# A change to a kernel

A Trainium2 kernel in raw Bass. Each change is traced through the code before it is run; then its result is given, and at the end why.

## The inputs

From the reference program:

~~~python
D_MODEL = 1024
BATCH = 1
SEQ = 256
DEPTH = 2
GRID_W = 64
CTX_LEN = 256
HEAD_DIM = 64
ATTN_WIDTH = D_MODEL // 2
N_Q_HEADS = ATTN_WIDTH // HEAD_DIM
N_KV_HEADS = N_Q_HEADS // 4
GQA_GROUP = N_Q_HEADS // N_KV_HEADS
KV_WIDTH = N_KV_HEADS * HEAD_DIM
POOL_WINDOWS = (2, 4, 8, 16)
N_POOL_GROUPS = len(POOL_WINDOWS)
POOL_WIDTH = D_MODEL // 4
POOL_GROUP = POOL_WIDTH // N_POOL_GROUPS
N_FOURIER_GROUPS = 4
FOURIER_WIDTH = D_MODEL // 4
FOURIER_GROUP = FOURIER_WIDTH // N_FOURIER_GROUPS
MIX_WIDTH = ATTN_WIDTH + POOL_WIDTH + FOURIER_WIDTH
Q_END = ATTN_WIDTH
K_END = Q_END + KV_WIDTH
KV_END = K_END + KV_WIDTH
POOL_END = KV_END + POOL_WIDTH
IN_WIDTH = POOL_END + FOURIER_WIDTH
D_FF = -(-8 * D_MODEL // (3 * 256)) * 256
Q_BLOCK = 128
ROPE_THETA = 10000.0
EPS = 1e-6
CONV_WIDTH = 512
CONV_K = 31
N_HEADS = 8
QK_DIM = 64
V_DIM = 2 * QK_DIM
ATTN_WIDTH_2 = N_HEADS * V_DIM
QK_COLS = N_HEADS * 2 * QK_DIM
D_FF_2 = 4 * D_MODEL
ROPE_BASE = 10000.0
CONV_OFF = 0
def setup_inputs(seed=0):
    out = dict(first_inputs(seed))
    for name, value in second_inputs(seed + 1).items():
        if name != "x":
            out[name + "_2"] = value
    return out
def setup_inputs(seed=0):
    import zlib
    import numpy as np
    out = dict(_drawn_inputs(seed))
    spreads = {}
    factors = {'b_ada': 2.813,
     'g_mix': 5.12,
     'g_ffn': 3.017,
     'q_gain': 8.0,
     'k_gain': 8.0,
     'pool_scale': 7.207,
     'norm1_g_2': 8.0,
     'b_gate_2': 64.0,
     'q_norm_g_2': 28.929,
     'k_norm_g_2': 25.067,
     'lam_q_2': 3.752,
     'lam_k_2': 3.771,
     'attn_norm_g_2': 64.0,
     'b_dw_2': 64.0,
     'conv_ln_g_2': 64.0,
     'conv_ln_b_2': 64.0,
     'norm2_g_2': 6.733}
    for name, (base, spread) in spreads.items():
        noise = np.random.default_rng([zlib.crc32(name.encode()), seed]).standard_normal(out[name].shape)
        drawn = base * np.exp(spread * noise) if base else spread * noise
        out[name] = __import__('jax').numpy.asarray(drawn.astype(out[name].dtype))
    for name, factor in factors.items():
        out[name] = (out[name] * factor).astype(out[name].dtype)
    return out
~~~

## The kernel

This version passes the check below. Parts that the changes do not touch are left out, as marked.

~~~python
from contextlib import ExitStack
import numpy as np
import concourse.bass as bass
from concourse import mybir
P = 128
F32 = mybir.dt.float32
F32R = mybir.dt.float32r
ALU = mybir.AluOpType
ACT = mybir.ActivationFunctionType
AX_X = mybir.AxisListType.X
D = 1024
KD = D // P
NX = 256
NT = 512
HD = 64
FF1 = 2816
FF2 = 4096
CONV_K = 31
PAD = CONV_K // 2
EPS = 1e-6
GRID_W = 64
WINDOWS = (2, 4, 8, 16)
PPAD = 8
RAW = 4
HL = 4
AHEAD = 3
UNIT = 1024
ADA_BANKS = 3
LAYERS = 4
UNITS_IN = (1, 2, 2, 2, 2, 2)
LAM_INIT = [0.8 - 0.6 * float(np.exp(-0.3 * i)) for i in range(2)]
class Step:
    by_k = False
    def __init__(self, kind=None, i=None, number=None, layer=None, src=None, k0=None, nk=None, n=None, role=None, m=None,
                 gain=None, func=None, dst=None, dst_free=None, other=None, free=None, gate=None, wk0=None, tile=None,
                 k=None, ready=None, mat=None, q=None, slot=None, slot_free=None, norm_done=None, block=None, item=None,
                 bank=None, half=None, which=None, stream=None, what=None, idx=None, h=None, j=None, glu=None, ev=None,
                 first=None, qslot=None, kslot=None, vslot=None, c0=None, keys=None, steps=None, units=None,
                 blocks=None, place=None, total=None, psum=None, sq=None, r=None, made=None,
                 ox=None, todo=None):
        self.kind, self.i, self.number, self.layer, self.src, self.k0 = kind, i, number, layer, src, k0
        self.nk, self.n, self.role, self.m, self.gain, self.func = nk, n, role, m, gain, func
        self.dst, self.dst_free, self.other, self.free, self.gate, self.wk0 = dst, dst_free, other, free, gate, wk0
        self.tile, self.k, self.ready, self.mat, self.q, self.slot = tile, k, ready, mat, q, slot
        self.slot_free, self.norm_done, self.block, self.item, self.bank, self.half = slot_free, norm_done, block, item, bank, half
        self.which, self.stream, self.what, self.idx, self.h, self.j = which, stream, what, idx, h, j
        self.glu, self.ev, self.first, self.qslot, self.kslot, self.vslot = glu, ev, first, qslot, kslot, vslot
        self.c0, self.keys, self.steps, self.units, self.blocks, self.place = c0, keys, steps, units, blocks, place
        self.todo = todo
        self.early, self.splits = False, 0
        self.tail, self.part, self.ahead, self.seam, self.nested, self.square, self.over = False, None, True, None, False, None, "aux"
        self.total, self.psum, self.sq, self.r, self.made, self.ox = total, psum, sq, r, made, ox
VEC = {}
def _columns():
    at = 0
    for layer in range(LAYERS):
        first = layer < 2
        names = [("b_ada", 48), ("g1", 8), ("g2", 8), ("qg", 1), ("kg", 1)]
        names += [("pscale", 2)] if first else [("b_gate", 16), ("og", 1), ("b_dw", 4), ("ln_g", 4), ("ln_b", 4), ("w_dw", 4 * CONV_K)]
        for name, n in names:
            VEC[layer, name] = (at, at + n)
            at += n
    return at
NVEC = _columns()
def hidden_groups(layer):
    n = (FF1 if layer < 2 else FF2) // P
    return [list(range(a, min(a + 8, n))) for a in range(0, n, 8)]
def plan():
# ... lines 69 to 74 left out
    def signal(name, n=1):
        c[name] = c.get(name, 0) + n
        return name, c[name]
    def take(resource, slots, release):
        n = used.get(resource, 0)
        used[resource] = n + 1
        slot = n % slots
        before = last.get((resource, slot))
        last[resource, slot] = release
        return slot, before
    def use_aux(s, release=None, over="aux"):
        home = {"aux": ("aux", 0), "sc1": ("sc", 0)}[over]
        s.over = over
        s.aux_value = signal("aux_ready")[1]
        s.aux_free = last.get(home)
        s.rd = last[home] = release or signal("aux_read")
    def step(kind, **kw):
        s = Step(kind=kind, i=counts.get(kind, 0), **kw)
        counts[kind] = s.i + 1
        steps.append(s)
        return s
    def after(name):
        return name, c.get(name, 0)
    def wb(layer, mat, m, src, k0, nk, n, role, part=None, again=None, **kw):
# ... lines 99 to 105 left out
        s.part = part
        s.c0 = s.c0 or 0
        s.finished = signal("part_done") if part == 0 else ("wb_done", w + 1)
        release = {"q": "out_act", "v": "out_act", "pool": "out_act", "sg": "out_act", "sig": "out_act"}.get(role, "out_dve")
        rel = signal(release)
        if third:
            s.out, s.out_free = {"pt": 2, "pv": 3}[third], last.get((third, 0))
            last[third, 0] = rel
        else:
            s.out, s.out_free = take("out", out_slots, rel)
        s.rel = rel
        s.group = [s]
        return s
    def together(*group, seam=None):
        for a in group:
            a.group = list(group)
            a.seam = seam
    def beside(block, bank="pt"):
        nonlocal third
        third = bank
        block()
        third = None
    def finish_mix(s, n=1):
        s.mix = signal("mix_ready", n)
    def qk_block(layer, mat, m, n, gain, sq="sq", slot=None):
        s = wb(layer, mat, m, "act", 0, KD, n, "q", gain=gain, sq=sq, slot=slot)
        s.sq_free = last.get((sq, 0))
        s.qg, s.qg_free = take("qg", 2, None)
        s.dst_free = last.get(("qT", slot)) if slot is not None else None
        return s
    def turn_place(s, q):
        if q.layer == 2:
            s.pt, s.pt_free = "pv", last.get(("pv", 0))
            last["pv", 0] = signal("turn_read")
        else:
            s.pt, s.pt_free = take("pt", 2, signal("turn_read"))
    def query_sum(q):
        s = step("qsum", q=q, n=q.n, ready=q.rel, block=q.layer // 2)
        use_aux(s)
        last[q.sq, 0] = ("aux_ready", s.aux_value)
        s.guess = signal("q_guess")
        s.turned = signal("turn_ready")
        turn_place(s, q)
        return s
    def query_finish(r, between=lambda: None):
        between()
        s = step("qrope", q=r.q, r=r)
        s.done = signal("qk_ready")
        s.norm = signal("q_norm")
        s.rq_free = last.get(("rq", r.q.slot))
        last["qg", r.q.qg] = s.done
        return s
    def rstd(k, n, ready, mat="ones", sq="sq", q=None, c0=0, over="aux", square=None):
        s = step("rstd", k=k, n=n, ready=ready, mat=mat, sq=sq, q=q, c0=c0)
        use_aux(s, over=over)
        last[sq, 0] = ("aux_ready", s.aux_value)
# ... lines 162 to 171 left out
    def newton(r):
        s = step("newton", r=r, n=r.n)
        r.done = signal("rstd_done")
        s.row_free = last.get(("row", r.slot))
        return r
    def spread_rows(r, release):
        s = step("rows", r=r, n=r.n)
        use_aux(s, release, r.over)
        r.spread = last["row", r.slot] = ("aux_ready", s.aux_value)
        return s
    def qk_norm(q):
        return rstd(HD, q.n, q.rel, "heads", sq=q.sq, q=q)
    def qk_turn(r, between=lambda: None):
        step("turn", q=r.q, block=r.q.layer // 2)
        between()
        newton(r)
    def qk_finish(r, dst, slot, dst_free):
        q = r.q
        done = signal("qk_ready")
        spread_rows(r, done)
        s = step("rope", q=q, n=q.n, dst=dst, slot=slot, dst_free=dst_free, norm_done=r.spread, block=q.layer // 2)
        s.done = last["qg", q.qg] = done
        return s
    def scores(item):
        item.sc = signal("score_exp")
        _, item.sc_free = take("sc", 1, item.sc)
        item.e, item.e_free = take("e", 2, None)
        item.sums = (item.e, 0) if item.first else (item.oslot, item.c0 // P)
        item.sums_free = None if item.first else last.get(("sums", item.oslot))
        item.tiles = 2 if item.keys[0] else 1
        item.s_done = signal("scores_done")
        last["qT", item.qslot] = item.s_done
        last["rq", item.qslot] = item.sc
        item.number = step("S", item=item).i
    def normalize(item):
        item.p_ready = signal("p_ready")
        step("N", item=item)
    def turn_probs(item):
        s = step("T", item=item)
        s.pt = []
        for h in range(2 if item.first else 1):
            ev = signal("pt_read")
            pt, free = take("pt", 2 if item.first or item.layer == 3 else 1, ev)
            pts, pts_free = take("pts", 2, None)
            s.pt.append(Step(bank=pt, free=free, ev=ev, slot=pts, slot_free=pts_free))
        last["e", item.e] = s.pt[-1].ev
        item.pt = s.pt
    def values(item):
        s = step("PV", item=item)
        item.pv_done = signal("pv_done")
        for p in item.pt:
            last["pts", p.slot] = item.pv_done
        s.pv_free = last.get(("pv", 0))
    def outputs(item):
        s = step("O", item=item)
        if item.first:
            s.hi = signal("lin_hi")
        else:
            s.o_free = last.get(("o", item.oslot))
        last["pv", 0] = signal("mix_ready") if item.first else signal("o_ready")
        item.o_done = last["pv", 0]
    def attend(items, fills, units=0):
        nonlocal before
        n = 2 * len(items)
        for j, item in enumerate(items):
            part = lambda k: [g for a in fills[k * len(fills) // n:(k + 1) * len(fills) // n] for g in [a()]]
            scores(item)
            if before:
                turn_probs(before)
            step("E", item=item)
            part(2 * j)
            pump(units - units // 2)
            normalize(item)
            if before:
                values(before)
            part(2 * j + 1)
            pump(units // 2)
            if before:
                outputs(before)
            before = item
    before = None
    def attend_last():
        nonlocal before
        turn_probs(before)
        values(before)
        outputs(before)
        before = None
    def transpose(src, made, v_slot, v_free):
        s = step("tt", src=src, n=made.n, ready=made.rel, slot=v_slot, slot_free=v_free)
        s.ev = signal("pt_read")
        s.pt, s.pt_free = take("pt", 1 if made.layer == 2 else 2, s.ev)
        last[src, 0] = s.ev
        return s
    def ada(layer, bank, half, k, psum="sc"):
        s = step("ada", layer=layer, bank=bank, half=half, k=k, psum=psum)
        s.used = signal("ada_used")
        raw.append(("ada", s))
        home = {"sc": ("sc", 0), "pt": ("pt", 1), "out": ("out", 1)}[psum]
        if (half, k) == (0, 0):
            s.sc_free = last.get(home)
        if (half, k) == (1, KD - 1):
            s.mods = last[home] = signal("mods_read")
            signal("mods_ready")
        return s
    out_slots = 2
    waiting = []
    def pump(n):
        for _ in range(min(n, len(waiting))):
            ada(*waiting.pop(0), psum="out")
    def ada_list(layer, banks=range(ADA_BANKS)):
        return [(layer, b, h, k) for b in banks for h in range(2) for k in range(KD)]
    def norm_square(m, c0, n, ready):
        s = step("nacc", m=m, n=n, c0=c0, ready=ready)
        s.sq_done = signal("square_done")
        if m == KD - 1:
            s.qg, s.qg_free = take("qg", 2, None)
        elif m:
            s.acc = signal("square_added")
            s.qg, s.qg_free = take("qg", 2, s.acc)
        else:
            s.sq_free = last.get(("sq", 0))
        return s
    def norm_rows(r):
        r.x0 = c.get("xn_ready", 0)
        newton(r)
        spread_rows(r, signal("xn_ready", KD))
# ... lines 298 to 312 left out
    def norm_part(layer, which, c0, n, over, square, act_free, nested=False):
        p = Step(layer=layer, which=which, c0=c0, n=n)
        p.over, p.square, p.act_free, p.nested = over, square, act_free, nested
        p.added = after("square_added")
        p.mods = ("mods_ready", layer * ADA_BANKS + (1 if which == 1 else 3))
        return p
    def part_sum(p):
        p.r = rstd(D, p.n, p.added, c0=p.c0, over=p.over, square=p.square)
        p.r.nested = p.nested
    def part_newton(p):
        newton(p.r)
    def part_rows(p):
        p.x0 = c.get("xn_ready", 0)
        p.rows = spread_rows(p.r, signal("xn_ready", KD))
        p.rows.nested = p.nested
        p.h0 = c.get("xh_ready", 0)
        signal("xh_ready", KD)
        p.a0 = c.get("act_ready", 0)
        signal("act_ready", KD)
    def part_tiles(p, a, b):
        for m in range(a, b):
            step("nxt", m=m, layer=p.layer, which=p.which, n=p.n, c0=p.c0, r=p)
    def seam_of(a, b, inside):
        s = Step()
        s.parts = [a, b]
        s.inside = {inside[0]: b.r, inside[1]: b.rows}
        return s
    def tail(make, layer, which, n, grouped=False):
        half = n // 2
        whole = KD if n == NX else KD - 3
        first = [make(0), make(1)]
# ... lines 344 to 349 left out
        for m in range(whole):
            if m >= len(first):
                first.append(make(m))
            if grouped or m > 1:
                sq = norm_square(m, 0, n, first[m].rel)
                sq.tail = True
# ... lines 356 to 371 left out
        def second(j):
            s = make(whole + j, n=half, c0=half, part=1, again=held[j])
            s.ahead = False
            return s
# ... lines 376 to 398 left out
    def resid(layer, mat, m, k0, nk, n, gate, **kw):
        s = wb(layer, mat, m, "mix", k0, nk, n, "resid", gate=gate, **kw)
        s.mods = ("mods_ready", layer * ADA_BANKS + (2 if gate == 16 else 3))
        return s
    def spread(main, fill):
        n = len(main)
        done = 0
        for j, f in enumerate(main):
            f()
            upto = (j + 1) * len(fill) // n
            for g in fill[done:upto]:
                g()
            done = upto
    def ffn(layer, n, fill, seam):
        first = layer < 2
        todo = []
        groups = hidden_groups(layer)
        state = {"w_out_end": len(blocks)}
        act_made = after("act_ready")
        def up(g, j, tile, half):
            def go():
                if first:
                    if half == 0:
                        s = wb(layer, "w_gate", tile, "act", 0, KD, n, "sg", func=ACT.Silu)
                        s.src_ready = act_made
                        s.qg, s.qg_free = take("sgl", 2, None)
                        state["sg"] = s
                        return
# ... lines 427 to 430 left out
                else:
                    s = wb(layer, "w_mlp1", tile, "act", 0, KD, n, "sqr")
                    s.relu = signal("relu_done")
                    s.sg, s.sg_free = take("sgl", 2, s.rel)
                s.hf, s.hf_free = take("hf", 2, None)
                s.j = j
                s.mix_free = ("wb_done", state["down_end"]) if "down_end" in state else None
                s.mix_free = s.mix_free or ("wb_done", state.get("w_out_end", 0))
                s.hi = signal("hid_hi")
                finish_mix(s)
                last["hf", s.hf] = s.mix
            return go
        def down(g, m, n=n, **kw):
            s = resid(layer, "w_down", m, 0, len(groups[g]), n, 40, wk0=groups[g][0], **kw)
            s.by_k = True
            if m == KD - 1:
                state["down_end"] = len(blocks)
            return s
        for g, tiles in enumerate(groups):
            for j, t in enumerate(tiles):
                todo.append(up(g, j, t, 0))
                if first:
                    todo.append(up(g, j, t, 1))
            if g < len(groups) - 1:
                todo += [lambda g=g, m=m: down(g, m) for m in range(KD)]
        todo[0]()
# ... lines 457 to 464 left out
            def context_square(m):
                early.square = norm_square(m, NX, NX, ("ctx2_in", 16))
            def context_sum():
                early.p = norm_part(layer + 1, 1, NX, NX, "aux", early.square, ("wb_done", state["w_out_end"]))
                part_sum(early.p)
# ... lines 470 to 487 left out
        return seam_of(early.p, b, (2, 4))
    def q_items(first, qslot, kslot, vslot, tile, context, ready, q_norm):
        out = []
        for c0 in (0, P, NX) if context else (0, P):
            keys = (NX, NT) if c0 == NX else (0, NT)
            out.append(Step(first=first, qslot=qslot, kslot=kslot, vslot=vslot, tile=tile, c0=c0,
                                       keys=keys, ready=ready, norm_done=q_norm))
        return out
    def layer_first(layer, inside, units, r=None, seam=None):
        nonlocal out_slots
        both = layer == 0
# ... lines 499 to 505 left out
        def block(name, *args):
            def go():
                held[name] = qk_block(layer, *args) if name[0] in "kq" else w(*args[:-1], **args[-1])
            return go
        def turn_norm(name):
            def go():
                held[name, "r"] = qk_norm(held[name])
            return go
        def finish(name, dst, slot):
            def go():
                held[name, "done"] = qk_finish(held[name, "r"], dst, slot, last.get((dst, slot))).done
            return go
        def turn_query(name):
            def go():
                held[name, "r"] = query_sum(held[name])
            return go
        def finish_query(name):
            def go():
                s = query_finish(held[name, "r"])
                held[name, "done"], held[name, "norm"] = s.done, s.norm
            return go
        four = [None, None]
        def four_block(i):
            def go():
                four[i] = w("w_fr", i, n, "v", dst="ff", dst_free=last.get(("ff", 0)))
            return go
        def four_transpose(i):
            def go():
                four[i].t = transpose("ff", four[i], ("ft", 0), last.get(("ft", 0)))
            return go
        def four_tokens(i, stream):
            def go():
                s = step("dft", stream=stream, ready=four[i].t.ev, free=last.get(("uc", 0)) if stream == 0 else None)
                use_aux(s)
                last["ft", 0] = s.rd
                four[i].u = s.rd
            return go
        def four_channels(i):
            def go():
                s = step("dfc", n=n, ready=four[i].u, free=last.get(("fd", 0)))
                use_aux(s)
                last["uc", 0] = s.rd
                four[i].f = s.rd
            return go
        made = {}
        def mix_linear(kind, i):
            def go():
                s = step("lin", what=kind, idx=i, n=n, ready=four[i].f if kind == "w_four" else made["windows"].done)
                s.layer = layer
                use_aux(s)
                s.hf, s.hf_free = take("lf", 1, None)
                s.hi = signal("lin_hi")
                s.tile = (4 if kind == "w_pool" else 6) + i
                if kind == "w_pool":
                    last["pd", 0] = s.rd
                else:
                    last["fd", 0] = s.rd
                made[kind, i] = s
            return go
        def mix_low(kind, i):
            def go():
                s = step("linlo", made=made[kind, i])
                finish_mix(s)
                last["lf", 0] = s.mix
            return go
        def pool_block(i):
            def go():
                made["pool", i] = w("w_pl", i, n, "pool", dst_free=last.get(("pu", 0)))
            return go
        def windows():
            pw = step("windows", n=n, ready=made["pool", 1].rel, free=last.get(("pd", 0)))
            pw.done = signal("windows_done")
            last["pu", 0] = pw.done
            made["windows"] = pw
        def v_turn():
            held["vt"] = transpose("vf", held["v"], ("v", 0), last.get(("v", 0))).ev
        head = [block("k", "w_k", 0, NT, "kg"),
                block("v", "w_v", 0, NT, "v", dict(dst="vf", dst_free=last.get(("vf", 0)))),
# ... lines 584 to 588 left out
        beside(head[2], "pv")
        together(held["k"], held["v"], made["pool", 0], seam=seam)
        for f in head[3:]:
            f()
# ... lines 593 to 615 left out
    def layer_second(layer, seam, ada_head=()):
        both = layer == 2
# ... lines 618 to 622 left out
        def conv_taps(count):
            todo = []
            for _ in range(count):
                left = [t for t in range(len(glu)) if glu[t].role == "glu" and taps_done[t] < CONV_K]
                if not left:
                    break
                t = min(left, key=lambda t: (taps_done[t], t))
                before_it = tap_value[t]
                tap_value[t] = signal("tap_done")[1]
                todo.append((t, taps_done[t], before_it))
                taps_done[t] += 1
            if todo:
                step("tap", todo=todo, n=n, layer=layer, glu=[g.rel for g in glu])
        def taps_due(slots, per_head):
            left = 4 * CONV_K - sum(taps_done)
            return left if slots == 1 else max(0, -(-(left - 2 * 3 * slots // per_head) // slots))
        def conv_gate(t):
            g = w("w_cg", t, n, "sg", func=ACT.Sigmoid)
            g.qg, g.qg_free = take("sgl", 2, None)
            glu.append(g)
        def conv_value(t):
            g = glu[t]
            glu[t] = w("w_ca", t, n, "glu", other=g, free=last.get(("cz", 0)))
            last["sgl", g.qg] = glu[t].rel
        def conv_pair(t):
            conv_gate(t)
            conv_value(t)
        state = {}
        def conv_add():
            s = step("lna", n=n, layer=layer)
            s.taps = after("tap_done")
            state["sum"] = signal("ln_sum")
        def conv_mean():
            s = step("lnm", n=n, ready=state["sum"])
            use_aux(s)
            state["mean"] = s
        def conv_centre():
            s = step("lnc", n=n, made=state["mean"])
            s.sqs = signal("ln_sq", 4)
            state["centred"] = s
        def conv_squares():
            s = step("lnv", n=n, made=state["centred"])
            state["var"] = signal("ln_sum")
        def conv_rstd():
            state["r"] = newton(rstd(512, n, state["var"], sq="z"))
        def conv_scale():
            x0 = c.get("ln_x", 0)
            r = state["r"]
            spread_rows(r, signal("ln_x", 4))
            s = step("lnx", n=n, layer=layer, norm_done=r.spread)
            s.x0 = x0
            s.h0 = c.get("ln_h", 0)
            signal("ln_h", 4)
            signal("conv_ready", 4)
        def gate(tile):
            g = w("w_gt", tile, n, "sig", tile=tile)
            g.qg, g.qg_free = take("qg", 2, None)
            return g
        def product(g, mat, m, src, nk, role):
            y = wb(layer, mat, m, src, 0, nk, n, role, other=g)
            if role == "yattn":
                y.done = signal("s_done")
            last["qg", g.qg] = y.rel
            return y
        held = {}
        def head_work(h):
            def k_block():
                held["k", h] = qk_block(layer, "w_k", h, NT, "kg", sq="sqo")
            def v_block():
                held["v", h] = w("w_v", h, NT, "v", dst="vf", dst_free=last.get(("vf", 0)))
            def q_block():
                held["q", h] = qk_block(layer, "w_q", h, n, "qg", slot=h % 2)
            def k_norm():
                held["k", h] = qk_norm(held["k", h])
            def q_norm():
                held["q", h] = query_sum(held["q", h])
            def k_made():
                qk_turn(held["k", h], lambda: conv_taps(3))
            def k_done():
                held["kr", h] = qk_finish(held["k", h], "kT", h % 2, last.get(("kT", h % 2)))
            def v_turn():
                held["vt", h] = transpose("vf", held["v", h], ("v", h % 2), last.get(("v", h % 2)))
            def q_done():
                held["qr", h] = query_finish(held["q", h], lambda: conv_taps(3))
            return [q_block, k_block, q_norm, q_done, v_block, k_norm, k_made, k_done, v_turn]
        def out_norm(h):
            def total():
                s = step("osum", n=n, slot=h % 2, ready=held["o", h])
                s.ms = last["sums", h % 2] = signal("o_mean")
                s.guess = signal("o_guess")
                held["os", h] = s
            def scale():
                s = step("ox", n=n, made=held["os", h], slot=h % 2)
                s.x = signal("ox_ready")
                held["ox", h] = s
            def turn_back():
                s = step("ot", n=n, h=h, layer=layer, made=held["ox", h], slot=h % 2)
                s.hi = signal("ox_hi")
                use_aux(s, ("mix_ready", None))
                last["o", h % 2] = ("aux_ready", s.aux_value)
                held["ot", h] = s
            def low():
                s = step("oxlo", ox=held["ot", h])
                finish_mix(s)
                last["aux", 0] = s.mix
            return [total, scale, turn_back, low]
        conv_gates = []
        def conv_gate_of(m):
            def go():
                s = w("w_gt", m, n, "sig", tile=m)
                s.qg, s.qg_free = take("gate", 4, None)
                if m in (1, 2, 3):
                    s.qg_free = last[("qT", "kT", "v")[m - 1], 0]
                s.qg += 2
                conv_gates.append(s)
            return go
        def conv_product(m):
            def go():
                g = conv_gates[m]
                y = wb(layer, "w_conv_out", m, "conv", 0, 4, n, "yconv", other=g)
                last["gate", g.qg - 2] = y.rel
            return go
        ada_left = list(ada_head)
        q_block, k_block, q_norm, q_done, v_block, k_norm, k_made, k_done, v_turn = head_work(0)
        k_block()
        q_block()
        beside(v_block)
        together(held["k", 0], held["q", 0], held["v", 0], seam=seam)
        conv_gate(0)
        q_norm()
        q_done()
        conv_value(0)
        k_norm()
        k_made()
        v_turn()
        conv_gate(1)
        k_done()
        conv_value(1)
        conv_taps(3)
        for h in range(8):
            its = q_items(False, h % 2, h % 2, h % 2, h, both, (held["kr", h].done, held["qr", h].done, held["vt", h].ev),
                          held["qr", h].norm)
            for it in its:
                it.layer = layer
                it.oslot = h % 2
            def mark(h=h):
                held["o", h - 1] = after("o_ready")
            q_block, k_block, q_norm, q_done, v_block, k_norm, k_made, k_done, v_turn = head_work(h + 1) if h < 7 else [lambda: None] * 9
            total, scale, turn_back, low = out_norm(h - 1) if h else [lambda: None] * 4
            mark = mark if h else lambda: None
            if both:
                groups = [[q_block], [], [mark, q_norm, q_done, k_block], [total], [k_norm, k_made, v_block, k_done],
                          [scale, v_turn], [turn_back, low], []]
            else:
                groups = [[q_block], [k_block, q_norm, q_done], [mark, total, k_norm, k_made, v_block, k_done, scale],
                          [v_turn, turn_back, low]]
            if h < 2:
                if both:
                    groups[2 + 4 * h].append(lambda h=h: conv_gate(2 + h))
                    groups[3 + 4 * h].append(lambda h=h: conv_value(2 + h))
                else:
                    groups[3].append(lambda h=h: conv_pair(2 + h))
            if h == 6:
                groups[-1].append(conv_add)
            if h == 7:
                g, p = conv_gate_of, conv_product
                if both:
                    parts = [[g(0), conv_mean, conv_centre], [conv_squares, g(1), conv_rstd], [conv_scale, g(2)], [g(3)],
                             [p(0), g(4)], [p(1), g(5)], [p(2), g(6)], [p(3), g(7)]]
                else:
                    parts = [[g(0), conv_mean, conv_centre, conv_squares, g(1), conv_rstd], [conv_scale, g(2), g(3)],
                             [p(0), g(4), p(1), g(5)], [p(2), g(6), p(3), g(7)]]
                for a, b in zip(groups, parts):
                    a += b
            if both:
                groups = groups[:4] + [groups[4] + groups[5], groups[6] + groups[7]]
            for j, g in enumerate(groups):
                slots = (7 - h) * len(groups) - j - 1
                if slots > 0:
                    g.append(lambda slots=slots: conv_taps(taps_due(slots, len(groups))))
                for _ in range(UNITS_IN[j] if ada_left else 0):
                    unit = ada_left.pop(0)
                    g.append(lambda a=unit: ada(*a, psum="pt"))
                    if unit[2:] == (1, KD - 1) or not ada_left:
                        break
            attend(its, [lambda g=g: [f() for f in g] for g in groups])
            last["kT", h % 2] = after("scores_done")
            last["v", h % 2] = ("pv_done", c.get("pv_done", 0) + 1)
        attend_last()
        held["o", 7] = after("o_ready")
        total, scale, turn_back, low = out_norm(7)
        total()
        conv_product(4)()
        conv_product(5)()
        scale()
        conv_product(6)()
        conv_product(7)()
        gates = [gate(KD)]
        turn_back()
        low()
        gates.append(gate(KD + 1))
        def merge(y):
            s = step("merge", m=y.m, n=n)
            s.act_free = gates[-1].finished
            s.s_done = y.done
            s.xh = signal("xh_ready")
            signal("act_ready")
        made = []
# ... lines 831 to 839 left out
        for y in made[KD - 2:]:
            merge(y)
        last["cz", 0] = after("act_ready")
        def out(m, n=n, **kw):
            s = wb(layer, "w_out2", m, "act", 0, KD, n, "resid", gate=16, **kw)
            s.mods = ("mods_ready", layer * ADA_BANKS + 2)
            return s
        return tail(out, layer, 2, n, grouped=both)
    for a in ada_list(0, [0])[:8]:
        ada(*a)
    for m in range(KD):
        square = norm_square(m, 0, NT, None)
    r = rstd(D, NT, after("square_added"), square=square)
    for a in ada_list(0, [0])[8:12]:
        ada(*a)
    norm_rows(r)
    step("nx0", n=NT, norm_done=r.spread)
    for a in ada_list(0, [0])[12:]:
        ada(*a)
    step("lam")
    seam = layer_first(0, ada_list(0, [1, 2]) + ada_list(1, [0]), 4, r)
    seam = ffn(0, NT, [lambda a=a: ada(*a) for a in ada_list(1, [1])], seam)
    seam = layer_first(1, ada_list(1, [2]), 2, seam=seam)
    seam = ffn(1, NX, [lambda a=a: ada(*a) for a in ada_list(2, [0])], seam)
    seam = layer_second(2, seam, ada_list(2, [1, 2]) + ada_list(3))
    seam = ffn(2, NT, [], seam)
    seam = layer_second(3, seam)
    ffn(3, NX, [], seam)
    stream, w_at = [], 0
    extra = [e for e in raw if e[0] == "ctx2"]
    def split_upto(n):
        nonlocal w_at
        while w_at < min(n, len(blocks)):
            stream.append(("w", w_at))
            w_at += 1
    for s in steps:
        if s.kind == "lam":
            split_upto(AHEAD)
        elif s.kind == "wb":
            split_upto(s.number + 1 + AHEAD)
            if extra and s.src_ready == ("act_ready", extra[0][1][1]):
                stream.append(extra.pop(0))
        elif s.kind == "ada":
            s.r = sum(1 for e in stream if e[0] != "ctx2")
            stream.append(("ada", s))
    units = stream
    place = {}
    r = 0
    for e in units:
        if e[0] == "w":
            place[e[1]] = r
        if e[0] != "ctx2":
            r += 1
    return Step(steps=steps, units=units, blocks=blocks, place=place, total=c)
PLAN = plan()
def build(nc, xin, ctx2, vec, cvec, lamv, wsmall, const, stream, out):
# ... lines 896 to 898 left out
    with ExitStack() as ctx:
        def sb(name, shape, dt=F32):
            return ctx.enter_context(nc.sbuf_tensor(name, shape, dt))
        def bank(name):
            return ctx.enter_context(nc.psum_tensor(name, [P, 512], F32))
# ... lines 904 to 952 left out
        scores_of = ctx.enter_context(nc.psum_tensor("sc", [P, 2, 512], F32))
# ... lines 954 to 959 left out
        def part(n):
            at[0] += n
            return consts[:, at[0] - n:at[0]]
# ... lines 963 to 989 left out
        ada_turn = stage[:, 4336:4848]
        ada_banks = {"sc": scb[0], "pt": ptb[1], "out": outb[1]}
        banks = {"aux": aux, "sc1": scb[1]}
        turn_banks = {0: ptb[0][:, 0:NX], 1: ptb[1][:, 0:NX], "pv": pvb[:, NX:NT]}
        def col(layer, name, j=0, n=1):
            a = VEC[layer, name][0] + j
            return vecs[:, a:a + n]
        names = """wb_done part_done out_act out_dve hi_ready lo_ready ada_used mods_read mods_ready square_done square_added
            aux_ready aux_read guess_ready rstd_done xn_ready xc_ready xh_ready act_ready qk_ready windows_done pt_ready pt_read
            scores_done max_ready score_exp p_ready pv_done mix_ready lin_hi hid_hi relu_done tap_done o_ready
            o_mean o_guess ox_ready ox_hi ln_sum ln_sq ln_x ln_h s_done ln_done vec_in cond_in x_in const_in ctx2_in small_in stored
            silu_ready turn_ready turn_read dve_seq act_seq pool_seq bank_zero lam_ready sum_exp q_guess q_norm conv_ready""".split()
        S = {n: ctx.enter_context(nc.semaphore(n)) for n in names}
        landed = [ctx.enter_context(nc.semaphore(f"landed{j}")) for j in range(RAW)]
        block = ctx.enter_context(nc.Block())
        def wait(eng, what):
            if what is not None and what[1] > 0:
                eng.wait_ge(S[what[0]], what[1])
        def wait_landed(eng, r):
            eng.wait_ge(landed[r % RAW], 16 * (r // RAW + 1))
        def halves(n):
            return range(n // NX)
# ... lines 1012 to 1046 left out
        def _(pe):
            seen = {"act": 0, "mix": 0, "conv": 0}
            def need(src, name, value):
                if value > seen[src]:
                    seen[src] = value
                    pe.wait_ge(S[name], value)
# ... lines 1053 to 1065 left out
            def spread_rows(s):
                wait(pe, s.r.done)
                wait(pe, s.aux_free)
                wide = HD if s.r.mat == "heads" else P
                to = banks[s.over]
                for t in range(s.n // P):
                    for h in range(P // wide):
                        row = n_r[:, s.r.slot, 2 * t + h:2 * t + h + 1].to_broadcast([P, wide])
                        ins = nc.tensor.matmul(to[wide * h:wide * (h + 1), t * P:(t + 1) * P], row, ident, start=True, stop=True)
                ins.then_inc(S["aux_ready"], 1)
            for s in steps:
# ... lines 1077 to 1142 left out
                elif s.kind == "rstd" and not s.nested:
                    sum_squares(s)
                    if s.q:
                        wait(pe, s.pt_free)
                        nc.tensor.matmul(turn_banks[s.pt], swap[s.block], qg[:, s.q.qg, 0:NX], start=True, stop=True)\
                            .then_inc(S["turn_ready"], 1)
# ... lines 1149 to 1154 left out
                elif s.kind == "qsum":
# ... lines 1156 to 1160 left out
                    ins.then_inc(S["aux_ready"], 1)
                    wait(pe, s.pt_free)
                    nc.tensor.matmul(turn_banks[s.pt], swap[s.block], qg[:, s.q.qg, 0:NX], start=True, stop=True)\
                        .then_inc(S["turn_ready"], 1)
                elif s.kind == "tt":
                    src = vf if s.src == "vf" else f_in
                    wait(pe, s.ready)
                    wait(pe, s.pt_free)
                    for t in range(s.n // P):
                        ins = nc.tensor.transpose(ptb[s.pt][:, t * P:(t + 1) * P], src[:, t * P:(t + 1) * P], ident)
# ... lines 1171 to 1212 left out
                elif s.kind == "T":
                    it = s.item
                    wait(pe, it.p_ready)
                    for h, t in enumerate(s.pt):
                        wait(pe, t.free)
                        for k in range(NT // P):
                            ins = nc.tensor.transpose(ptb[t.bank][:, k * P:(k + 1) * P], e_t[:, 2 * it.e + h, k * P:(k + 1) * P], ident)
                        ins.then_inc(S["pt_ready"], 1)
                elif s.kind == "PV":
# ... lines 1222 to 1226 left out
                    for h, t in enumerate(it.pt):
                        wait(pe, t.ev)
                        rows = slice(HD * h, HD * h + HD)
                        for q in range(it.tiles):
# ... lines 1231 to 1247 left out
                    nc.tensor.matmul(aux[:, 0:s.n], ones, z_sq[:, 0, 0:s.n], start=True, stop=True).then_inc(S["aux_ready"], 1)
        @block.scalar
        def _(act):
            chain = [0]
            tables = [None]
            def exp_tables():
                if tables[0] != "exp":
                    nc.scalar.preload_act_table_set("natural_log_exp_and_others")
                    tables[0] = "exp"
            def link(ins):
                chain[0] += 1
                ins.then_inc(S["act_seq"], 1)
                act.wait_ge(S["act_seq"], chain[0])
            def split_hi(number):
                if number >= last_block:
                    return
                wait_landed(act, place[number])
                if number >= HL:
                    act.wait_ge(S["wb_done"], number - HL + 1)
                n = blocks[number][3] * P
                nc.scalar.copy(w_hi[:, number % HL, 0:n], raw[:, place[number] % RAW, 0:n]).then_inc(S["hi_ready"], 1)
            held = []
            def hidden_hi():
                if held:
                    s = held.pop()
                    act.wait_ge(S["out_dve"], s.rel[1])
                    wait(act, s.mix_free)
                    nc.scalar.copy(mix_hi[:, s.j, 0:s.n], e_t[:, 2 + s.hf, 0:s.n]).then_inc(S["hid_hi"], 1)
# ... lines 1276 to 1278 left out
            for s in steps:
# ... lines 1280 to 1358 left out
                elif s.kind == "qsum":
                    w = 2 * (s.n // P)
                    act.wait_ge(S["aux_ready"], s.aux_value)
                    if s.i:
                        act.wait_ge(S["q_norm"], s.i)
                    exp_tables()
                    guess = nc.scalar.activation(q_y[:, 0:w], aux[:, 0:w], ACT.Ln, bias=eps[:, 1:2])
# ... lines 1366 to 1400 left out
                elif s.kind == "tt":
                    dst = v_t[:, s.slot[1], :, :] if s.slot[0] == "v" else f_tok
                    act.wait_ge(S["pt_ready"], s.ev[1])
                    wait(act, s.slot_free)
                    nt = s.n // P
                    nc.scalar.copy(dst[:, 0:nt, :], ptb[s.pt][:, 0:s.n].rearrange("p (t n) -> p t n", n=P)).then_inc(S["pt_read"], 1)
                elif s.kind == "lin":
                    wait(act, s.rd)
# ... lines 1409 to 1424 left out
                elif s.kind == "T":
                    for t in s.pt:
                        act.wait_ge(S["pt_ready"], t.ev[1])
                        wait(act, t.slot_free)
                        nc.scalar.copy(p_t[:, t.slot, :, :], ptb[t.bank][:, :].rearrange("p (t n) -> p t n", n=P))\
# ... lines 1430 to 1454 left out
                elif s.kind == "ot":
                    act.wait_ge(S["aux_ready"], s.aux_value)
                    nc.scalar.activation(mix_hi[:, s.h, 0:s.n], aux[:, 0:s.n], ACT.Copy, scale=col(s.layer, "og")).then_inc(S["ox_hi"], 1)
                elif s.kind == "lnc":
                    wait(act, s.made.rd)
# ... lines 1460 to 1475 left out
            def link(ins):
                chain[0] += 1
                ins.then_inc(S["pool_seq"], 1)
                pool.wait_ge(S["pool_seq"], chain[0])
# ... lines 1480 to 1505 left out
        def _(dve):
            chain = [0]
            held = []
            def link(ins):
                chain[0] += 1
                ins.then_inc(S["dve_seq"], 1)
                dve.wait_ge(S["dve_seq"], chain[0])
            def split_lo(number):
                if number >= last_block:
                    return
                dve.wait_ge(S["hi_ready"], number + 1)
                n = blocks[number][3] * P
                nc.vector.tensor_tensor(w_lo[:, number % HL, 0:n], raw[:, place[number] % RAW, 0:n],
                                        w_hi[:, number % HL, 0:n].bitcast(F32), ALU.subtract).then_inc(S["lo_ready"], 1)
            due = []
            def split_due(s=None):
                if due:
                    split_lo(due.pop())
                if s is None:
                    return
                if s.layer in (1, 3) and s.role in ("q", "v", "pool", "glu", "sig", "yconv", "yattn"):
                    due.append(s.number + AHEAD)
                else:
                    split_lo(s.number + AHEAD)
            def hidden_lo():
                if held:
                    s = held.pop()
                    dve.wait_ge(S["hid_hi"], s.hi[1])
                    nc.vector.tensor_tensor(mix_lo[:, s.j, 0:s.n], e_t[:, 2 + s.hf, 0:s.n],
                                            mix_hi[:, s.j, 0:s.n].bitcast(F32), ALU.subtract).then_inc(S["mix_ready"], 1)
# ... lines 1536 to 1545 left out
            for s in steps:
# ... lines 1547 to 1631 left out
                elif s.kind == "rstd":
                    if s.q:
                        if s.i == 1:
                            dve.wait_ge(S["const_in"], 32)
                        dve.wait_ge(S["turn_ready"], s.turned[1])
                        nc.vector.tensor_tensor(turn[:, :], rope_s[s.block], turn_banks[s.pt], ALU.mult).then_inc(S["turn_read"], 1)
                elif s.kind == "qsum":
                    g = qg[:, s.q.qg, 0:NX]
# ... lines 1640 to 1642 left out
                    dve.wait_ge(S["turn_ready"], s.turned[1])
                    nc.vector.tensor_tensor(turn[:, :], rope_s[s.block], turn_banks[s.pt], ALU.mult).then_inc(S["turn_read"], 1)
                elif s.kind == "qrope":
                    dst = q_t[:, s.q.slot, 0:NX]
# ... lines 1647 to 1653 left out
                    nc.vector.scalar_tensor_tensor(out=rq[:, s.q.slot, 0:w], in0=q_sq[:, 0:w], scalar=1.5, in1=q_y[:, 0:w],
                                                   op0=ALU.add, op1=ALU.mult).then_inc(S["q_norm"], 1)
                elif s.kind == "newton":
                    w = 2 * (s.n // P)
# ... lines 1658 to 1671 left out
                    def xn(m):
                        if m > 1 or not s.early:
                            nc.vector.tensor_tensor(e_t[:, m % 2, 0:s.n], x[:, m, 0:s.n], aux[:, 0:s.n], ALU.mult)\
                                .then_inc(S["xn_ready"], 1)
                        if s.n == NT:
                            dve.wait_ge(S["xn_ready"], s.x0 + m + 1)
                            t = e_t[:, m % 2, NX:NT]
                            nc.vector.tensor_scalar(t, t, mods[:, s.layer, c1 + 8 + m, 1:2], mods[:, s.layer, c1 + m, 1:2],
                                                    ALU.mult, ALU.add).then_inc(S["xc_ready"], 1)
                    def lo(m):
                        dve.wait_ge(S["xh_ready"], s.h0 + m + 1)
                        nc.vector.tensor_tensor(act_lo[:, m, 0:s.n], e_t[:, m % 2, 0:s.n], act_hi[:, m, 0:s.n].bitcast(F32),
                                                ALU.subtract).then_inc(S["act_ready"], 1)
# ... lines 1685 to 1843 left out
                    def zn(t):
                        nc.vector.tensor_tensor(z_sq[:, t, 0:s.n], z_sum[:, t, 0:s.n], aux[:, 0:s.n], ALU.mult).then_inc(S["ln_x"], 1)
                    def zlo(t):
                        dve.wait_ge(S["ln_h"], s.h0 + t + 1)
                        nc.vector.tensor_tensor(conv_lo[:, t, 0:s.n], z_sq[:, t, 0:s.n],
                                                conv_hi[:, t, 0:s.n].bitcast(F32), ALU.subtract).then_inc(S["conv_ready"], 1)
# ... lines 1850 to 1859 left out
    first = layer_of < 2
# ... lines 1861 to 1903 left out
def constants():
# ... lines 1905 to 1922 left out
    both = np.concatenate([np.cos(turn), np.sin(turn)], axis=1)
# ... lines 1924 to 1926 left out
    scale = 1 / np.sqrt(NX * HD)
    parts += [np.tile(np.cos(turn) * scale, (2, 1)), np.tile(-np.sin(turn) * scale, (2, 1))]
# ... lines 1929 to 1934 left out
def pack_vectors(inputs):
    out = np.zeros((P, NVEC), np.float32)
    def put(layer, name, a):
        c0, c1 = VEC[layer, name]
        out[:, c0:c1] = a
    for layer in range(LAYERS):
        i = layer % 2
        tiles = lambda a: a.reshape(-1, P).T
        if layer < 2:
# ... lines 1944 to 1946 left out
            put(layer, "qg", np.tile(inputs["q_gain"][i], 2)[:, None])
            put(layer, "kg", np.tile(inputs["k_gain"][i], 2)[:, None])
            put(layer, "pscale", tiles(inputs["pool_scale"][i]))
        else:
# ... lines 1951 to 1953 left out
            put(layer, "qg", np.tile(inputs["q_norm_g_2"][i], 2)[:, None])
            put(layer, "kg", np.tile(inputs["k_norm_g_2"][i], 2)[:, None])
# ... lines 1956 to 1978 left out
def kernel(**inputs):
    import concourse.bacc as bacc
    from concourse.bass_utils import run_bass_kernel_spmd
    inputs = {k: np.asarray(v) for k, v in inputs.items()}
    arrays = layouts(inputs)
    nc = bacc.Bacc("TRN2", target_bir_lowering=False, num_devices=1, dynamic_dma_scratch_size=1024)
    aps = [nc.dram_tensor(n, a.shape, mybir.dt.from_np(a.dtype), kind="ExternalInput").ap() for n, a in arrays.items()]
    out = nc.dram_tensor("out", (D, NX), F32, kind="ExternalOutput").ap()
    build(nc, *aps, out)
    r = run_bass_kernel_spmd(nc, [arrays], core_ids=[0])
    return np.ascontiguousarray(r.results[0]["out"].T)[None]
~~~

## The check

Each version is built for the chip and then run in the instruction-level simulator with its race detector on. The run must end, and the outputs must be finite and agree with the reference within bounds. A version can fail by a data race, a semaphore race, a deadlock, NaN or inf, wrong values, a read of memory that it has not written, or a refusal by the build. The simulator fills memory that was never written with NaN and refuses most reads of bytes that still belong to an earlier tile.

## Change 1, to the kernel above

~~~diff
--- before.py
+++ after.py
@@ -27,7 +27,7 @@
 UNIT = 1024
 ADA_BANKS = 3
 LAYERS = 4
-UNITS_IN = (1, 2, 2, 2, 2, 2)
+UNITS_IN = {2: (1, 1, 1, 1, 1, 1), 3: (1, 1, 1, 2)}
 LAM_INIT = [0.8 - 0.6 * float(np.exp(-0.3 * i)) for i in range(2)]
 class Step:
     by_k = False
@@ -134,7 +134,7 @@
         s.dst_free = last.get(("qT", slot)) if slot is not None else None
         return s
     def turn_place(s, q):
-        if q.layer == 2:
+        if q.layer >= 2:
             s.pt, s.pt_free = "pv", last.get(("pv", 0))
             last["pv", 0] = signal("turn_read")
         else:
@@ -211,7 +211,7 @@
         s.pt = []
         for h in range(2 if item.first else 1):
             ev = signal("pt_read")
-            pt, free = take("pt", 2 if item.first or item.layer == 3 else 1, ev)
+            pt, free = take("pt", 2 if item.first else 1, ev)
             pts, pts_free = take("pts", 2, None)
             s.pt.append(Step(bank=pt, free=free, ev=ev, slot=pts, slot_free=pts_free))
         last["e", item.e] = s.pt[-1].ev
@@ -259,7 +259,7 @@
     def transpose(src, made, v_slot, v_free):
         s = step("tt", src=src, n=made.n, ready=made.rel, slot=v_slot, slot_free=v_free)
         s.ev = signal("pt_read")
-        s.pt, s.pt_free = take("pt", 1 if made.layer == 2 else 2, s.ev)
+        s.pt, s.pt_free = take("pt", 2 if made.layer < 2 else 1, s.ev)
         last[src, 0] = s.ev
         return s
     def ada(layer, bank, half, k, psum="sc"):
@@ -774,7 +774,7 @@
                 groups = [[q_block], [], [mark, q_norm, q_done, k_block], [total], [k_norm, k_made, v_block, k_done],
                           [scale, v_turn], [turn_back, low], []]
             else:
-                groups = [[q_block], [k_block, q_norm, q_done], [mark, total, k_norm, k_made, v_block, k_done, scale],
+                groups = [[q_block], [k_block], [mark, q_norm, q_done, total, k_norm, k_made, v_block, k_done, scale],
                           [v_turn, turn_back, low]]
             if h < 2:
                 if both:
@@ -800,7 +800,7 @@
                 slots = (7 - h) * len(groups) - j - 1
                 if slots > 0:
                     g.append(lambda slots=slots: conv_taps(taps_due(slots, len(groups))))
-                for _ in range(UNITS_IN[j] if ada_left else 0):
+                for _ in range(UNITS_IN[layer][j] if ada_left else 0):
                     unit = ada_left.pop(0)
                     g.append(lambda a=unit: ada(*a, psum="pt"))
                     if unit[2:] == (1, KD - 1) or not ada_left:
@@ -861,9 +861,9 @@
     seam = ffn(0, NT, [lambda a=a: ada(*a) for a in ada_list(1, [1])], seam)
     seam = layer_first(1, ada_list(1, [2]), 2, seam=seam)
     seam = ffn(1, NX, [lambda a=a: ada(*a) for a in ada_list(2, [0])], seam)
-    seam = layer_second(2, seam, ada_list(2, [1, 2]) + ada_list(3))
+    seam = layer_second(2, seam, ada_list(2, [1, 2]) + ada_list(3, [0]))
     seam = ffn(2, NT, [], seam)
-    seam = layer_second(3, seam)
+    seam = layer_second(3, seam, ada_list(3, [1, 2]))
     ffn(3, NX, [], seam)
     stream, w_at = [], 0
     extra = [e for e in raw if e[0] == "ctx2"]
~~~

### Trace

**1. The diff, hunk by hunk.**
- `UNITS_IN` becomes a dict: six ones for layer 2, and (1, 1, 1, 2) for layer 3.
- `turn_place` sends rotary turns of layer 3 to `"pv"` (`pvb[:, NX:NT]`), as layer 2 had.
- `turn_probs` gives layer 3 only pt slot 0.
- `transpose` gives layer 3 only pt slot 0.
- The layer 3 `groups` move `q_norm, q_done` from group 1 to group 2, after `mark`.
- The index becomes `UNITS_IN[layer][j]`.
- Layer 2 is given 32 + 16 ada units instead of 80. Layer 3 is given 32, in bank `ptb[1]`.

**2. Do all the ada units get issued?** `ada_list` gives 16 units per bank (2 halves × 8 k).

In layer 2, `groups` is merged to 4 + 1 + 1 = 6 entries, so j runs 0..5 and the tuple has six entries. Eight heads × 6 = 48 places for 48 units. With one unit per group the `break` never drops a place. Units 1–16 complete bank (2,1) at head 2, j=3; 17–32 complete (2,2) at head 5, j=1; unit 48, the last of (3,0), falls in head 7, j=5.

In layer 3 there are four groups and four entries, five units per head. Heads 0–2 issue 15. Head 3, j=0 issues unit 16, (1, KD-1), and breaks with nothing lost. Head 3 continues to 20, head 4 to 25, head 5 to 30, and head 6 issues 31 and 32 at j=0 and j=1. Then `ada_left` is empty and `if ada_left else 0` guards the index. Every unit is placed.

**3. Is each modulation made before it is awaited?** `mods_ready` counts banks in issue order: (2,0) is 7, (2,1) 8, (2,2) 9, (3,0) 10, (3,1) 11, (3,2) 12.

Layer 2's `out` waits for 2*3+2 = 8 and its second norm for 2*3+3 = 9, both issued before the end of its heads. Layer 3's first norm, made in `ffn(2, ...)`, waits for 3*3+1 = 10, which layer 2 now still issues. Layer 3's `out` waits for 11 and its second norm and down gate for 12, both issued by head 6, before `tail`. No wait points at a later bank.

**4. Is `ptb[1]` owned by ada alone in layer 3?** At (0,0), `s.sc_free = last.get(home)` with home ("pt", 1); at the end `last[home]` becomes `mods_read`. For (3,1) that is the read of (3,0), so accumulation cannot restart over unread values.

Other takers of pt in layer 3: `turn_probs` now has `2 if item.first else 1`, hence n % 1 = 0; `transpose` has 1 for layer ≥ 2; `turn_place` uses pv; `beside(v_block)` uses `last.get((third, 0))`, slot 0. The `rstd` body is partly left out, but its visible `s.pt` indexes the same `turn_banks`, and the layer 2 ada units already relied on its turns avoiding pt 1. That the hidden lines call `turn_place` cannot be seen, but the helper's test on `q.layer` has no other visible purpose beyond `query_sum`.

The PSUM rule in the Trainium skill is that different banks may be used at once by two engines. ACT copying `ptb[0]` while PE accumulates in `ptb[1]` therefore does not collide.

**5. Can a turn land between PV and its output in layer 3?** This would be the serious fault: `values` writes pv, and `outputs` sets `last["pv", 0]` only after `part(2 * j + 1)`. A turn in an odd part would overwrite unread sums, and its release would be lost.

Layer 3 has two items, n = 4, and four fills, so part k is exactly group k. Group 1 (odd) is now `[k_block]` alone. Group 2 is even: it runs after `outputs` of j=0 and before `values` of j=1. Numbers for head h: `outputs` at j=0 sets last pv to `o_ready` v; the q turn waits for v and leaves `turn_read` t; the k turn waits for t and leaves t+1; `values` at j=1 takes `pv_free` = t+1. Group 3 holds `v_turn, turn_back, low`, with no turn among them. The extra `conv_pair` for h < 2 holds none either.

In layer 2, n = 6 and the turns are in parts 2 and 4, both even. Head 0 of layer 3 has `before` None; its prelude turns chain on layer 2's last `o_ready`. The hunk that moves `q_norm` is what closes this.

**6. Does moving `q_norm, q_done` disturb buffers?** q uses `"sq"` and k uses `"sqo"`, so `k_block` before `q_norm` does not share squares. For `qg` with two slots, the prelude gives k0 slot 0 and q0 slot 1; head 1 gives q1 slot 0 and k1 slot 1, freed by the dones of k0 and q0. `q_block` and `k_block` were already taken in that order ahead of `q_norm`, so the indices are the old ones. `turn` in SBUF: `qrope` precedes k's `rstd` on DVE, as before. The next item reading head h+1's q is in the next `attend`, after group 2.

`conv_taps(3)` inside `q_done` moves too. At h=6, j=2, slots = 4 - 2 - 1 = 1 and `taps_due` returns all that is left; `conv_add` is in group 3. No tap is left out.

**7. Does the new turn chain lock up?** PE's q turn waits for `o_ready` of an O step issued earlier. PE's k turn waits for `turn_read` from DVE's `qsum`, which precedes the k step on DVE. `values` on PE then waits for k's `turn_read`, produced by DVE's `rstd` branch. No visible edge points backward.

**8. Raw ring with deferred splits.** In layer 3, `split_due` defers `split_lo` for roles q, v, sig and others to the next call. Could ada units sit behind an unsplit block? The stream of a middle head is w(q+3), ada, w(k+3), ada, w(v+3), ada, ada, ada, w(next q+3). With RAW = 4, w(v+3) at place p and the next weight at p+4 share a slot. The unit at p+2 needs w(k+3) at p-2, popped by DVE at the v block at the latest. The three units occupy p+1..p+3, so none needs p. Only w(next q+3) needs it, and that is popped at the next q block at the latest. Block q itself was split two to three blocks earlier, so PE can compute it.

Whether ACT could reach `split_hi` for p+4 ahead of something that DVE needs before its pop lies in left-out lines; `split_due` pops first when called. The `if s is None` form also shows calls outside the blocks. The loading order comes from `PLAN`, so the host packing and `s.r` follow the new order, though `pack_stream` is left out. A possible risk, not a shown cycle.

**9. Lifetime of ada's SBUF inputs.** `ada_turn` is in `stage`, and the silu values must survive `ffn(2)` into layer 3. The carving is left out. Units already ran through layers 0–2 and the earlier ffns, and layer 3 uses the same second-kind buffers at smaller n. No visible line overwrites them.

**10. Weighing.** No fault is established. The riskiest new access is layer 3's turn into `pvb[:, NX:NT]`, closed by group 1 becoming `[k_block]` and by `last["pv", 0] = signal("turn_read")` before `values`. The remaining doubt is the raw ring against the deferred splits, where a fault would be a deadlock. The forecast is a pass.

Verdict before the run: it passes the check (chance of passing: 82 in 100).

### Result

The version passed the check.

## Why change 1 passed

A near version failed with a data race:

~~~text
PsumBankConflict: PSUM bank conflict (core 0): Activation READ(pv) and the earlier PE WRITE(pv) both use PSUM bank 6, partitions 0-31, and nothing orders them: the earlier instruction is PE instruction #9899 and engine Activation is only synchronized with PE instructions through #9898.
Prior Instruction I-12962 :  PE Matmult wait:S[o_ready]>=25 out=[dt.float32@pv_set+256:[[512, 128], [1, 256]]] in=[dt.float32@qg_set:[[1024, 128], [1, 256]], dt.float32@consts_set+512:[[3328, 128], [1, 128]]] start_tensor_calc=True stop_tensor_calc=True tile_size=(128, 128) tile_position=(0, 0)  update:S[turn_ready]++1
[cut]
~~~

From that version to this one:

~~~diff
--- before.py
+++ after.py
@@ -775,5 +775,5 @@
                           [scale, v_turn], [turn_back, low], []]
             else:
-                groups = [[q_block], [k_block, q_norm, q_done], [mark, total, k_norm, k_made, v_block, k_done, scale],
+                groups = [[q_block], [k_block], [mark, q_norm, q_done, total, k_norm, k_made, v_block, k_done, scale],
                           [v_turn, turn_back, low]]
             if h < 2:
~~~

The riskiest move sends layer 3's rotary turns to `pvb[:, NX:NT]`, the bank that `values` fills and `outputs` reads. `attend` runs `part(2 * j + 1)` between those two. With two items and four fills, part k is group k, so groups 1 and 3 fall in that gap. The new lists put `[k_block]` in group 1 and `q_norm` in group 2. Group 2 runs after the `outputs` call of j=0, which serves the item before, and ahead of the `values` call of j=1, whose `pv_free` is then the last turn's `turn_read`.

The near version left `q_norm` in group 1. Layer 2 makes 8 × 3 = 24 `o_ready` signals; layer 3's head 0 makes the 25th. At head 1, j=0, PV is issued, then the turn, which waits only for `o_ready` 25: the message's `wait:S[o_ready]>=25`, out `pv_set+256`, update `turn_ready`. The Activation read, likely the O step (its lines are left out), knows PE only through #9898; the turn is #9899.

The rule is the message's and the Trainium skill's PSUM rule: two engines in one bank and quadrant must be ordered, whatever the columns. In the kernel before change 1 the same group order was safe because layer 3's turns used `take("pt", 2, ...)`.

On a chip. No chip run of this version is shown, and a pass in the simulator leaves that open.

The trace in hindsight. The forecast was right. Step 5 decided it: group 1 is an odd part, and the changed line keeps every turn out of it. Step 5's harm, "would overwrite unread sums", rests on left-out lines: PV's output columns are not printed, and the run reports a bank conflict with a turn that writes columns 256 to 511, not overwritten sums. Step 4 infers that `rstd` calls `turn_place`. Step 6's absolute `qg` slots depend on left-out takes; the alternation holds either way. Step 7 does not trace the left-out DVE lines of `qsum`. The pass settles, in the simulator, the doubts of steps 8 and 9 about the raw ring and ada's inputs. Recounted: 48 and 32 units, `mods_ready` 7 to 12, and `slots` 1 all hold.

To carry over. When a result is moved into a PSUM bank that another stage fills and reads, check on the issue schedule that no writer of that bank and quadrant falls between the fill and its reader's release with nothing ordering it and the reader, even at disjoint columns.
